# A change to a kernel

A Trainium2 kernel in Tile. Each change is traced through the code before it is run; then its result is given, and at the end why.

## The reference

~~~python
import math
import jax, jax.numpy as jnp
from jax import lax
import numpy as np
D_MODEL = 1024
BATCH = 1
SEQ = 1024
DEPTH = 1
CHUNK = 64
LEFT_CHUNKS = 8
BAND = (LEFT_CHUNKS + 1) * CHUNK
Q_BLOCK = 128
EPS = 1e-6
NEG = -1e30
A_HEADS = 8
A_HEAD_DIM = 64
A_WIDTH = A_HEADS * A_HEAD_DIM
REL_CLIP = 128
B_HEADS = 4
B_HEAD_DIM = 64
B_V_DIM = 2 * B_HEAD_DIM
B_QK_WIDTH = B_HEADS * 2 * B_HEAD_DIM
B_WIDTH = B_HEADS * B_V_DIM
T5_BUCKETS = 32
T5_MAX_DIST = 128
N_BRANCH = 2
D_FF = 2816
MIX_IN = 3 * A_WIDTH + 2 * B_QK_WIDTH + B_WIDTH + N_BRANCH * D_MODEL
SPLITS = list(np.cumsum([A_WIDTH, A_WIDTH, A_WIDTH, B_QK_WIDTH, B_QK_WIDTH, B_WIDTH]).tolist())
kernel_name = "hybrid_chunk_band_diff_attn_gated_macaron"
def rms_norm(x, g):
    xf = x.astype(jnp.float32)
    y = xf * lax.rsqrt(jnp.mean(xf * xf, axis=-1, keepdims=True) + EPS)
    return (y * g.astype(jnp.float32)).astype(x.dtype)
def swiglu_ffn(x, w_in, w_out):
    gate, up = jnp.split(x @ w_in, 2, axis=-1)
    return (jax.nn.silu(gate) * up) @ w_out
def t5_bucket(rel):
    nb = T5_BUCKETS // 2
    ret = jnp.where(rel > 0, nb, 0)
    n = jnp.abs(rel)
    max_exact = nb // 2
    nf = jnp.maximum(n, 1).astype(jnp.float32)
    large = max_exact + (jnp.log(nf / max_exact) / math.log(T5_MAX_DIST / max_exact)
                         * (nb - max_exact)).astype(jnp.int32)
    large = jnp.minimum(large, nb - 1)
    return ret + jnp.where(n < max_exact, n, large)
def chunked_band_attention(q, k, v, rel_table):
    b, s, h, d = q.shape
    nc = s // CHUNK
    qc = q.reshape(b, nc, CHUNK, h, d)
    pad = ((0, 0), (LEFT_CHUNKS * CHUNK, 0), (0, 0), (0, 0))
    kp = jnp.pad(k, pad).reshape(b, nc + LEFT_CHUNKS, CHUNK, h, d)
    vp = jnp.pad(v, pad).reshape(b, nc + LEFT_CHUNKS, CHUNK, h, d)
    kb = jnp.concatenate([kp[:, i:i + nc] for i in range(LEFT_CHUNKS + 1)], axis=2)
    vb = jnp.concatenate([vp[:, i:i + nc] for i in range(LEFT_CHUNKS + 1)], axis=2)
    sc = jnp.einsum('bcqhd,bckhd->bhcqk', qc, kb).astype(jnp.float32) * (d ** -0.5)
    qi = jnp.arange(CHUNK)[:, None]
    kj = jnp.arange(BAND)[None, :]
    rel = kj - LEFT_CHUNKS * CHUNK - qi
    bias = rel_table[:, jnp.clip(rel, -REL_CLIP, REL_CLIP) + REL_CLIP]
    sc = sc + bias[:, None].astype(jnp.float32)
    key_pos = (jnp.arange(nc)[:, None] - LEFT_CHUNKS) * CHUNK + jnp.arange(BAND)[None, :]
    sc = jnp.where((key_pos >= 0)[None, None, :, None, :], sc, NEG)
    p = jax.nn.softmax(sc, axis=-1).astype(v.dtype)
    o = jnp.einsum('bhcqk,bckhd->bcqhd', p, vb)
    return o.reshape(b, s, h * d)
def diff_attention(q, k, v, t5_table, lam, lambda_init, subln_g):
    b, s, h, _, d = q.shape
    nqb = s // Q_BLOCK
    qblocks = q.reshape(b, nqb, Q_BLOCK, h, 2, d).transpose(1, 0, 2, 3, 4, 5)
    key_pos = jnp.arange(s)
    key_chunk = key_pos // CHUNK
    scale = d ** -0.5
    def block(args):
        qblk, bi = args
        q_pos = bi * Q_BLOCK + jnp.arange(Q_BLOCK)
        sc = jnp.einsum('bqhrd,bkhrd->bhrqk', qblk, k).astype(jnp.float32) * scale
        bias = t5_table[:, t5_bucket(key_pos[None, :] - q_pos[:, None])]
        sc = sc + bias[None, :, None].astype(jnp.float32)
        allowed = key_chunk[None, :] <= (q_pos // CHUNK)[:, None]
        sc = jnp.where(allowed, sc, NEG)
        p = jax.nn.softmax(sc, axis=-1)
        attn = p[:, :, 0] - lam * p[:, :, 1]
        return jnp.einsum('bhqk,bkhe->bqhe', attn.astype(v.dtype), v)
    o = lax.map(block, (qblocks, jnp.arange(nqb)))
    o = o.transpose(1, 0, 2, 3, 4).reshape(b, s, h, 2 * d)
    o = rms_norm(o, subln_g) * (1.0 - lambda_init)
    return o.reshape(b, s, h * 2 * d)
def setup_inputs(seed: int = 0) -> dict:
    key = jax.random.key(seed)
    ks = jax.random.split(key, 24)
    def dense(k, shape, fan_in):
        return jax.random.normal(k, shape, jnp.float32) * (fan_in ** -0.5)
    def gain(k, shape):
        return 1.0 + 0.05 * jax.random.normal(k, shape, jnp.float32)
    L = DEPTH
    return {
        "x": jax.random.normal(ks[0], (BATCH, SEQ, D_MODEL), jnp.float32),
        "ffn1_norm": gain(ks[1], (L, D_MODEL)),
        "ffn1_w_in": dense(ks[2], (L, D_MODEL, 2 * D_FF), D_MODEL),
        "ffn1_w_out": dense(ks[3], (L, D_FF, D_MODEL), D_FF),
        "mix_norm": gain(ks[4], (L, D_MODEL)),
        "w_mix_in": dense(ks[5], (L, D_MODEL, MIX_IN), D_MODEL),
        "b_gate": 0.02 * jax.random.normal(ks[6], (L, N_BRANCH * D_MODEL), jnp.float32),
        "rel_bias_a": 0.1 * jax.random.normal(ks[7], (L, A_HEADS, 2 * REL_CLIP + 1), jnp.float32),
        "lambda_q1": 0.1 * jax.random.normal(ks[8], (L, B_HEAD_DIM), jnp.float32),
        "lambda_k1": 0.1 * jax.random.normal(ks[9], (L, B_HEAD_DIM), jnp.float32),
        "lambda_q2": 0.1 * jax.random.normal(ks[10], (L, B_HEAD_DIM), jnp.float32),
        "lambda_k2": 0.1 * jax.random.normal(ks[11], (L, B_HEAD_DIM), jnp.float32),
        "subln_g": gain(ks[12], (L, B_V_DIM)),
        "t5_bias": 0.1 * jax.random.normal(ks[13], (B_HEADS, T5_BUCKETS), jnp.float32),
        "w_branch_a": dense(ks[14], (L, A_WIDTH, D_MODEL), A_WIDTH),
        "w_branch_b": dense(ks[15], (L, B_WIDTH, D_MODEL), B_WIDTH),
        "w_o": dense(ks[16], (L, D_MODEL, D_MODEL), D_MODEL),
        "ffn2_norm": gain(ks[17], (L, D_MODEL)),
        "ffn2_w_in": dense(ks[18], (L, D_MODEL, 2 * D_FF), D_MODEL),
        "ffn2_w_out": dense(ks[19], (L, D_FF, D_MODEL), D_FF),
        "final_norm": gain(ks[20], (D_MODEL,)),
    }
def reference(x, ffn1_norm, ffn1_w_in, ffn1_w_out, mix_norm, w_mix_in, b_gate, rel_bias_a,
              lambda_q1, lambda_k1, lambda_q2, lambda_k2, subln_g, t5_bias,
              w_branch_a, w_branch_b, w_o, ffn2_norm, ffn2_w_in, ffn2_w_out, final_norm):
    b, s, _ = x.shape
    for li in range(DEPTH):
        x = x + 0.5 * swiglu_ffn(rms_norm(x, ffn1_norm[li]), ffn1_w_in[li], ffn1_w_out[li])
        u = rms_norm(x, mix_norm[li])
        proj = u @ w_mix_in[li]
        q_a, k_a, v_a, q_b, k_b, v_b, gate_logits = jnp.split(proj, SPLITS, axis=-1)
        y_a = chunked_band_attention(q_a.reshape(b, s, A_HEADS, A_HEAD_DIM),
                                     k_a.reshape(b, s, A_HEADS, A_HEAD_DIM),
                                     v_a.reshape(b, s, A_HEADS, A_HEAD_DIM),
                                     rel_bias_a[li])
        lambda_init = 0.8 - 0.6 * math.exp(-0.3 * li)
        lam = (jnp.exp(jnp.sum(lambda_q1[li].astype(jnp.float32) * lambda_k1[li].astype(jnp.float32)))
               - jnp.exp(jnp.sum(lambda_q2[li].astype(jnp.float32) * lambda_k2[li].astype(jnp.float32)))
               + lambda_init)
        y_b = diff_attention(q_b.reshape(b, s, B_HEADS, 2, B_HEAD_DIM),
                             k_b.reshape(b, s, B_HEADS, 2, B_HEAD_DIM),
                             v_b.reshape(b, s, B_HEADS, B_V_DIM),
                             t5_bias, lam, lambda_init, subln_g[li])
        g_a, g_b = jnp.split(jax.nn.sigmoid(gate_logits + b_gate[li]), 2, axis=-1)
        merged = g_a * (y_a @ w_branch_a[li]) + g_b * (y_b @ w_branch_b[li])
        x = x + merged @ w_o[li]
        x = x + 0.5 * swiglu_ffn(rms_norm(x, ffn2_norm[li]), ffn2_w_in[li], ffn2_w_out[li])
    return rms_norm(x, final_norm)
_drawn_inputs = setup_inputs
def setup_inputs(seed=0):
    import zlib
    import numpy as np
    out = dict(_drawn_inputs(seed))
    spreads = {}
    factors = {'b_gate': 8.0,
     'rel_bias_a': 8.0,
     'lambda_k1': 8.0,
     'lambda_q2': 8.0,
     'subln_g': 3.158,
     't5_bias': 2.675,
     'ffn2_norm': 3.146}
    for name, (base, spread) in spreads.items():
        noise = np.random.default_rng([zlib.crc32(name.encode()), seed]).standard_normal(out[name].shape)
        drawn = base * np.exp(spread * noise) if base else spread * noise
        out[name] = __import__('jax').numpy.asarray(drawn.astype(out[name].dtype))
    for name, factor in factors.items():
        out[name] = (out[name] * factor).astype(out[name].dtype)
    return out
~~~

## The kernel

This version passes the check below. Parts that the changes do not touch are left out, as marked.

~~~python
import math
from contextlib import ExitStack
import concourse.bass as bass
import concourse.tile as tile
from concourse import mybir
from concourse.masks import make_identity
from concourse._compat import with_exitstack
F32 = mybir.dt.float32
F32R = mybir.dt.float32r
AF = mybir.ActivationFunctionType
ALU = mybir.AluOpType
PSUM = bass.MemoryType.PSUM
DRAM = bass.MemoryType.DRAM
P = 128
S = 1024
D = 1024
NT = S // P
KT = D // P
HALF = 512
FF = 2816
NF = FF // P
NK = NF // 2
A_HEADS, A_DIM = 8, 64
B_HEADS, B_DIM = 4, 64
REL_CLIP = 128
EPS = 1e-6
BIG = 1e30
LAMBDA_INIT = 0.8 - 0.6 * math.exp(0.0)
QA, KA, VA, QB, KB, VB, GATE = 0, 512, 1024, 1536, 2048, 2560, 3072
# ... lines 30 to 37 left out
RAW, WU, TF, TT = 10, 10, 10, 3
WA = 640
EA = 768
WB = 1024
MIX = [n * 12 // 32 for n in range(32)] + [16]
HEADS = 5
SKEW = 32
EB = 1152
@with_exitstack
def hybrid_layer_kernel(ctx, tc, x, ffn1_norm, ffn1_w_in, ffn1_w_out, mix_norm, w_mix_in,
# ... lines 48 to 53 left out
    const = ctx.enter_context(tc.tile_pool(name="const", bufs=1))
    small = ctx.enter_context(tc.tile_pool(name="small", bufs=4))
    sb = ctx.enter_context(tc.tile_pool(name="sb", bufs=1))
    dram = ctx.enter_context(tc.tile_pool(name="dram", bufs=1, space=DRAM))
    def big(shape, name, dtype=F32R):
        return sb.tile(shape, dtype, tag="big", bufs=14, name=name)
    def raw_tile(shape, name="raw", dtype=F32):
        return sb.tile(shape, dtype, tag="raw", bufs=RAW, name=name)
    def unit(shape, name="unit"):
        return sb.tile(shape, F32R, tag="w", bufs=WU, name=name)
    def temp(shape, name="temp"):
        return sb.tile(shape, F32, tag="f", bufs=TF, name=name)
    def wtemp(shape, name, dtype=F32):
        return sb.tile(shape, dtype, tag="t", bufs=TT, name=name)
    def branch_unit(shape, name):
        return wtemp(shape, name, F32R)
    ident = const.tile([P, P], F32, name="ident")
    make_identity(nc, ident)
    junk = const.tile([P, D], mybir.dt.bfloat16, name="junk")
    neg_half = const.tile([P, 1], F32, name="neg_half")
    nc.vector.memset(neg_half, -0.5)
    def split(src, hi, lo, scale=None, on_pool=False):
        if scale is None:
            nc.scalar.copy(out=hi, in_=src)
        else:
            nc.scalar.activation(out=hi, in_=src, func=AF.Copy, scale=scale)
        h = hi.bitcast(F32)
        if scale is None:
            (nc.gpsimd if on_pool else nc.vector).tensor_tensor(out=lo, in0=src, in1=h, op=ALU.subtract)
        else:
            nc.vector.scalar_tensor_tensor(out=lo, in0=src, scalar=scale, in1=h,
                                           op0=ALU.mult, op1=ALU.subtract)
    def split_units(src, make=unit, on_pool=False):
        hi, lo = (make(list(src.shape), n) for n in ("whi", "wlo"))
        split(src, hi, lo, on_pool=on_pool)
        return hi, lo
    def add(out_, a, b, op=ALU.add):
        nc.vector.tensor_tensor(out=out_, in0=a, in1=b, op=op)
    def w_cols(w, c0, n, k0=0, nk=KT):
        return w.rearrange("(k p) f -> p k f", p=P)[:, k0:k0 + nk, c0:c0 + n]
    def load(src, tile_):
        nc.sync.dma_start(out=tile_, in_=src)
        return tile_
    def move(eng, dst, src):
        eng.dma_start(out=dst.bitcast(F32), in_=src.bitcast(F32))
    def mm3(ps, a, b, first, last, shared=False):
        nc.tensor.matmul(ps, a[0], b[0], start=first, stop=False, skip_group_check=shared)
        nc.tensor.matmul(ps, a[0], b[1], start=False, stop=False, skip_group_check=shared)
        nc.tensor.matmul(ps, a[1], b[0], start=False, stop=last, skip_group_check=shared)
    def load_gain(g, eng=nc.gpsimd):
        t = sb.tile([P, D], F32, tag="gain", bufs=1, name="gain")
        eng.dma_start(out=t, in_=g.partition_broadcast(P))
        return t
    def rsqrt(v, tag="r", bufs=4):
        r = small.tile([P, 1], F32, tag=tag, bufs=bufs, name="r")
        nc.gpsimd.tensor_tensor(out=r, in0=v, in1=neg_half, op=ALU.pow)
        return r
    def halves(xt):
        return [xt[:, :HALF], xt[:, HALF:]]
    def store_rows(dst, xt):
        for d in range(2):
            nc.sync.dma_start(out=dst[:, d * HALF:(d + 1) * HALF], in_=xt[d])
    PRODUCTS = (("A11", "B11", "q"), ("S1", "T1", "r"), ("A12", "B21", "s"), ("S2", "T2", "q"),
                ("S4", "B22", "r"), ("S3", "T3", "q"), ("A22", "N4", "q"))
    U_OPS = ("A11", "A12", "S1", "S2", "S3", "S4", "A22")
    def new_u(names):
        return {n: tuple(big([P, 4, HALF], f"{n}{c}") for c in "hl") for n in names}
    class Row:
        def __init__(self, x):
            self.x, self.ssq = x, small.tile([P, 2], F32, tag="rsq", bufs=10, name="rsq")
        def take(self, d=None):
            c = slice(0, D) if d is None else slice(d * HALF, (d + 1) * HALF)
            nc.scalar.activation(out=junk[:, :c.stop - c.start], in_=self.x[:, c], func=AF.Square, scale=D ** -0.5,
                                 accum_out=self.ssq[:, d or 0:(d or 0) + 1])
        def scale(self, gain):
            v = small.tile([P, 1], F32, tag="v", name="v")
            nc.vector.tensor_scalar(out=v, in0=self.ssq[:, 0:1], scalar1=EPS, scalar2=None, op0=ALU.add)
            nc.vector.scalar_tensor_tensor(out=self.x, in0=self.x, scalar=rsqrt(v), in1=gain,
                                           op0=ALU.mult, op1=ALU.mult)
        def take_right(self, gain):
            self.take(1)
            r = self.x[:, HALF:]
            add(r, r, gain[:, HALF:], ALU.mult)
        def scale_halves(self, gain):
            v = small.tile([P, 1], F32, tag="v", name="v")
            nc.vector.scalar_tensor_tensor(out=v, in0=self.ssq[:, 0:1], scalar=EPS, in1=self.ssq[:, 1:2],
                                           op0=ALU.add, op1=ALU.add)
            r = rsqrt(v)
            left, right = halves(self.x)
            nc.scalar.activation(out=right, in_=right, func=AF.Copy, scale=r)
            nc.vector.scalar_tensor_tensor(out=left, in0=left, scalar=r, in1=gain[:, :HALF],
                                           op0=ALU.mult, op1=ALU.mult)
    def put(u, name, t, rows, ps):
        tr = ps.tile([P, 4, P], F32, tag="tr", bufs=2, name="tr")
        for k in range(4):
            nc.tensor.transpose(tr[:, k, :], rows[:, k * P:(k + 1) * P], ident)
        split(tr, *(v[:, :, t * P:(t + 1) * P] for v in u[name]))
    def norm0(t, row0, u, ps):
        for d, name in enumerate(("A11", "A12")):
            put(u, name, t, halves(row0.x)[d], ps)
    def norm1a(t, row0, row1, u, ps):
        (a11, a12), (a21, a22) = halves(row0.x), halves(row1.x)
        s1 = temp([P, HALF], "s1")
        add(s1, a21, a22)
        add(a21, a11, a21, ALU.subtract)
        put(u, "S1", t, s1, ps)
        add(a11, s1, a11, ALU.subtract)
        add(a12, a12, a11, ALU.subtract)
        put(u, "S2", t, a11, ps)
        put(u, "S4", t, a12, ps)
    def norm1b(t, row1, u, ps):
        put(u, "S3", t, halves(row1.x)[0], ps)
        put(u, "A22", t, halves(row1.x)[1], ps)
    def weight_ops(blocks, shape):
        t = {}
        def diff(name, a, b):
            t[name] = wtemp(shape, name)
            add(t[name], a, b, ALU.subtract)
            return t[name]
        def get(name):
            if name == "T1":
                diff("T1", blocks["B12"], blocks["B11"])
            elif name == "T2":
                diff("T2", blocks["B22"], t["T1"])
            elif name == "T3":
                diff("T3", blocks["B22"], blocks["B12"])
            elif name == "N4":
                diff("N4", blocks["B21"], t["T2"])
            return split_units(t[name] if name in t else blocks[name])
        return get
    class Combine:
        def __init__(self, ps, shape, sink):
            self.ps, self.shape, self.sink, self.held, self.chains = ps, shape, sink, {}, {}
            self.spill = False
        def acc(self, m):
            name = "p" if self.spill and m == 0 else PRODUCTS[m][2]
            first = name not in self.chains
            if first:
                n = math.prod(self.shape[1:])
                full = self.ps.tile([P, HALF], F32, tag="mm", bufs=6, name="prod")[:, :n]
                self.chains[name] = (full if len(self.shape) == 2 else
                                     full.rearrange("p (a b) -> p a b", a=self.shape[1]))
            return self.chains[name], first
        def after(self, m, p):
            def hold(name):
                self.held[name] = temp(self.shape, name)
                nc.scalar.copy(out=self.held[name], in_=p)
            def give(name, th, blk):
                h = self.held[name]
                add(h, p, h)
                self.sink(th, blk, h)
            if self.spill and m == 0:
                hold("p1")
            elif self.spill and m < 4:
                name, args = (None, ("c22",), ("c11", 0, 0), ("c12",))[m][0], ((0, 0) if m == 2 else None)
                self.held[name] = temp(self.shape, name)
                add(self.held[name], p, self.held["p1"])
# ... lines 211 to 214 left out
            elif m in (0, 1, 3):
                hold(("c11", "c22", None, "c12")[m])
            elif m == 2:
                give("c11", 0, 0)
# ... lines 219 to 223 left out
    def flush():
        while later:
            later.pop()()
    class Pair:
        def __init__(self, w, c1, c2, u, ps, sink, spill=False):
            self.w, self.c, self.u = w, (c1, c2), u
            self.sums = Combine(ps, [P, HALF], sink)
            self.todo = list(range(len(PRODUCTS)))
            self.spill = spill
            self.sums.spill = spill
        def product(self, m, get):
            an, bn, _ = PRODUCTS[m]
            w = get(bn)
            acc, first = self.sums.acc(m)
            for k in range(4):
                mm3(acc, [v[:, k, :] for v in w], [v[:, k, :] for v in self.u[an]],
                    first and k == 0, k == 3, not first)
            self.sums.after(m, acc)
        def load(self, n):
            return load(w_cols(self.w, self.c[n], P), raw_tile([P, KT, P]))
        def head(self):
            r1 = self.load(0)
            get = weight_ops({"B11": r1[:, :4], "B21": r1[:, 4:]}, [P, 4, P])
            for m in (0, 2):
                self.product(m, get)
                self.todo.remove(m)
        def rest(self):
            r1, r2 = (self.load(n) for n in range(2))
            get = weight_ops({"B11": r1[:, :4], "B21": r1[:, 4:], "B12": r2[:, :4], "B22": r2[:, 4:]},
                             [P, 4, P])
            for n, m in enumerate(self.todo[:-1]):
                self.product(m, get)
                if n == 0:
                    flush()
            later.append(lambda: self.product(self.todo[-1], get))
    def run_all(gen):
        for _ in gen:
            pass
    def ffn_in(w_in, u, ps, extra=None):
        silu, hid = [], {}
        def put(name, i, src):
            nc.sync.dma_start(out=h_ops[name][i], in_=src)
# ... lines 266 to 301 left out
        for p in pairs[:HEADS]:
            p.head()
            yield
        for j, p in enumerate(pairs):
            if j < HEADS:
                keeps[j][0, 0] = load(begun[j], temp([P, HALF], "gb"))
            if extra and j in (5, 8, 11, 14):
                with tc.issue_after(silu[-1].ins):
                    next(extra, None)
            p.rest()
    OUT = {"P1": ("A11", "B11", "q", 0, 0), "P2": ("A12", "B21", "s", 0, 0), "P3": ("S4", "B22", "r", 0, 1),
           "P4": ("A22", "N4", "q", 1, 0), "P5": ("S1", "T1", "r", 1, 1), "P6": ("S2", "T2", "q", 0, 1),
           "P7": ("S3", "T3", "q", 1, 1)}
    FFN_ORDER = ("P1", "P5", "P6", "P3", "P7", "P2", "P4")
    WO_ORDER = ("P1", "P2", "P6", "P5", "P3", "P7", "P4")
    FFN_LOADS = {(0, 0): (("B11", 0, 8),), (0, 1): (("B11", 8, 11), ("B12", 0, 4)),
# ... lines 318 to 320 left out
    WO_LOADS = {(0, 0): (("B11", 0, 4), ("B21", 0, 4), ("B12", 0, 4), ("B22", 0, 4))}
    def out_projection(w_out, operand, order, loads, scale, x_src, x_dst, ps,
# ... lines 323 to 326 left out
        steps = []
        rows, whole = [[[None, None] for _ in range(4)] for _ in range(2)], [None] * 4
        def load_block(name, i0, i1):
            n = 2 if name == "B11" else 4
            for j0 in range(i0, i1, n):
                r = min(n, i1 - j0)
                b = raw_tile([P, 2, HALF], name) if n == 2 else big([P, 4, HALF], name, F32)
                nc.sync.dma_start(out=b[:, :r], in_=wv[int(name[1]) - 1][
                    :, j0:j0 + r, (int(name[2]) - 1) * HALF:int(name[2]) * HALF])
                for i in range(r):
                    blocks[name, j0 + i] = b[:, i, :]
# ... lines 338 to 350 left out
        def prepare(th, dh):
            for t in range(4):
                if th:
                    whole[t] = whole[t] or raw_tile([P, D], "xc")
                    rows[1][t] = halves(whole[t])
                elif t % 2 == 0 and rows[0][t][1 - dh] is None:
                    xu = big([P, 2, 2, HALF], "x", F32)
                    for n in range(4):
                        rows[0][t + n // 2][n % 2] = xu[:, n // 2, n % 2, :]
                load(x_src[4 * th + t][:, dh * HALF:(dh + 1) * HALF], rows[th][t][dh])
        for m, name in enumerate(order):
# ... lines 362 to 364 left out
            if first:
                banks[chain] = [ps.tile([P, HALF], F32, tag=tag, bufs=n, name="po") for tag, n in
# ... lines 367 to 400 left out
    def drams(n, shape, name, dtype=F32):
        return [dram.tile(shape, dtype, name=f"{name}{i}") for i in range(n)]
    def stored(name, i, c=slice(0, HALF)):
        if name != "A11":
            return load(h_ops[name][i][:, c], temp([P, c.stop - c.start], "ha"))
        if i % 4 == 0:
            stored.tile = big([P, 4, HALF], "ha", F32)
        return load(h_ops[name][i], stored.tile[:, i % 4, :])
    def renorm(x_dst, gain, u, ps, projection, extra_heads=0):
        row0, row1 = [], []
        def early():
            u.update(new_u(("A11", "A12")))
            for t in range(4):
                row0.append(Row(load(x_dst[t], raw_tile([P, D], "xt"))))
            for t in range(4):
                row0[t].take()
                row0[t].scale(gain)
                norm0(t, row0[t], u, ps)
        def mid(rows):
            for t in range(4):
                row1.append(Row(rows[t]))
                nc.sync.dma_start(out=x_dst[4 + t][:, HALF:], in_=rows[t][:, HALF:])
                row1[t].take_right(gain)
        def late(rows):
            u.update(new_u(("S1", "S2", "S4")))
            for t in range(4):
# ... lines 427 to 429 left out
                for _ in range(1 + extra_heads * (t == 0)):
                    next(projection, None)
                norm1a(t, row0[t], row1[t], u, ps)
            next(projection, None)
            u.update(new_u(("S3", "A22")))
            for t in range(4):
# ... lines 436 to 447 left out
    diag_a = dram.tile([A_HEADS, SKEW, EA], F32, name="diag_a")
    diag_b = dram.tile([B_HEADS, SKEW, EB], F32, name="diag_b")
    rows = lambda a: [a[t * P:(t + 1) * P, :] for t in range(NT)]
    gsub = const.tile([P, 1], F32, name="gsub")
    bg = const.tile([P, 16], F32, name="bg")
    neg_lam = const.tile([P, 1], F32, name="neg_lam")
    lams = []
    def setup(ps):
        def stage(shape, name):
            return sb.tile(shape, F32, tag="gain", bufs=1, name=name)
        def negate(dst, src):
            nc.gpsimd.tensor_scalar(out=dst, in0=src, scalar1=-1.0, scalar2=None, op0=ALU.mult)
        for q, k in ((lambda_q1, lambda_k1), (lambda_q2, lambda_k2)):
            qk = []
            for v in (q, k):
                vt = small.tile([P, B_DIM], F32, tag="lv", bufs=2, name="lv")
                nc.gpsimd.dma_start(out=vt, in_=v[0].partition_broadcast(P))
                qk.append(vt)
            dot = small.tile([P, 1], F32, tag="dot", name="dot")
            nc.vector.tensor_tensor_reduce(out=qk[0], in0=qk[0], in1=qk[1], scale=1.0, scalar=0.0,
                                           op0=ALU.mult, op1=ALU.add, accum_out=dot)
            lams.append(dot)
        nc.gpsimd.dma_start(out=gsub, in_=subln_g[0].rearrange("(p o) -> p o", o=1))
        nc.gpsimd.tensor_scalar(out=gsub, in0=gsub, scalar1=1.0 - LAMBDA_INIT, scalar2=None, op0=ALU.mult)
        bg_rows = stage([16, P], "bg_rows")
        nc.gpsimd.dma_start(out=bg_rows, in_=b_gate[0].rearrange("(j p) -> j p", p=P))
        trb = ps.tile([P, 4, P], F32, tag="tr", bufs=2, name="trb")
        nc.tensor.transpose(trb[:, 0, :16], bg_rows, ident[:16, :16])
        nc.vector.tensor_copy(out=bg, in_=trb[:, 0, :16])
        def spread(src, heads, n):
            return bass.AP(src.tensor, src.offset, [[n, heads], [0, P // heads], [1, n]])
        def write_rows(diag, heads, length, src, e0, e1):
            r = P // heads
            for c in range(SKEW // r):
                nc.gpsimd.dma_start(out=diag[:, c * r:(c + 1) * r, e0:e1], in_=src)
        yield
        ea = stage([P, EA], "ea")
        n_clip = EA - (2 * REL_CLIP + 1)
        nc.gpsimd.dma_start(out=ea[:, n_clip:], in_=spread(rel_bias_a[0], A_HEADS, 2 * REL_CLIP + 1))
        negate(ea[:, n_clip:], ea[:, n_clip:])
        nc.gpsimd.tensor_copy(out=ea[:, :n_clip], in_=ea[:, n_clip:n_clip + 1].to_broadcast([P, n_clip]))
        write_rows(diag_a, A_HEADS, EA, ea, 0, EA)
        yield
        tb = small.tile([P, 32], F32, tag="tb", bufs=1, name="tb")
        nc.gpsimd.dma_start(out=tb, in_=spread(t5_bias, B_HEADS, 32))
        for e0, e1 in ((0, EB - HALF), (EB - HALF, EB)):
            eb = stage([P, EB - HALF], "eb")
            for lo, hi, b in T5_RUNS:
                i0, i1 = max(lo + 1023, e0), min(hi + 1024, e1)
                if i0 < i1:
                    negate(eb[:, i0 - e0:i1 - e0], tb[:, b:b + 1].to_broadcast([P, i1 - i0]))
            write_rows(diag_b, B_HEADS, EB, eb[:, :e1 - e0], e0, e1)
            yield
    with tc.tile_pool(name="ps1", bufs=1, space=PSUM) as ps:
        u = new_u(U_OPS)
        gain = load_gain(ffn1_norm[0], nc.scalar)
        ffn1 = ffn_in(ffn1_w_in[0], u, ps, setup(ps))
        row0, row1 = [], []
        for t in range(4):
            row0.append(Row(load(rows(x)[t], raw_tile([P, D], "xt"))))
            row0[t].take()
            row0[t].scale(gain)
            norm0(t, row0[t], u, ps)
        for t in range(4):
            next(ffn1, None)
            row1.append(Row(load(rows(x)[4 + t], raw_tile([P, D], "xt"))))
            row1[t].take()
            row1[t].scale(gain)
            norm1a(t, row0[t], row1[t], u, ps)
        next(ffn1, None)
        for t in range(4):
            norm1b(t, row1[t], u, ps)
        run_all(ffn1)
        u2 = {}
        def project_v(br, c0):
            rw = [load(w_cols(w_mix, c0, HALF, 2 * r, 2), raw_tile([P, 2, HALF])) for r in range(4)]
            gets = [weight_ops({"B11": rw[q][:, :, :256], "B12": rw[q][:, :, 256:],
                                "B21": rw[2 + q][:, :, :256], "B22": rw[2 + q][:, :, 256:]},
                               [P, 2, 256]) for q in range(2)]
            def make_sink(a):
                def sink(th, blk, ap):
                    for s in range(2):
                        o = sb.tile([P, HALF], F32R, tag="f", bufs=TF, name="vo")
                        if br == 0:
                            hi = bass.AP(o.tensor, o.offset, [o.ap[0], [256, 2], [192, 2], [1, 64]])
                            lo = bass.AP(o.tensor, o[:, 64:65].offset, [o.ap[0], [256, 2], [64, 2], [1, 64]])
                            src = ap[:, s, :].rearrange("p (a b d) -> p a b d", a=2, b=2)
                        else:
                            hi, lo = (o.rearrange("p (h c d) -> p h c d", h=2, c=2)[:, :, c, :] for c in range(2))
                            src = ap[:, s, :].rearrange("p (h d) -> p h d", h=2)
                        split(src, hi, lo)
                        t = 4 * th + 2 * a + s
                        move(nc.sync, v_d[br][t * P:(t + 1) * P, blk * HALF:(blk + 1) * HALF], o)
                return sink
            ch = [Combine(ps, [P, 2, 256], make_sink(a)) for a in range(2)]
            for ms in ((0, 1), (2, 3), (4, 5), (6,)):
                ops = {}
                for a in range(2):
                    for m in ms:
                        an, bn, _ = PRODUCTS[m]
                        if a == 0:
                            ops[m] = [g(bn) for g in gets]
                        acc, first = ch[a].acc(m)
                        for s in range(2):
                            c = slice((2 * a + s) * P, (2 * a + s + 1) * P)
                            for k in range(4):
                                mm3(acc[:, s, :], [v[:, k, c] for v in u2[an]],
                                    [v[:, k % 2, :] for v in ops[m][k // 2]],
                                    first and s == 0 and k == 0, k == 3, not (first and s == 0))
                        ch[a].after(m, acc)
        def qk_sink(n):
            def sink(th, blk, ap):
                hi = sb.tile([P, HALF], F32R, tag="f", bufs=TF, name="qkh")
                own = (th, blk) != (1, 0)
                lo = ap if own else temp([P, HALF], "qkl")
                split(ap, hi, lo, scale=-0.125 if blk == 0 else None)
                lo = lo.bitcast(F32R)
                for c, v in enumerate((hi, lo)):
                    move(nc.sync, (k_d if blk else q_d)[n][c, :, th * HALF:(th + 1) * HALF], v)
            return sink
        def gate_sink(j):
            def sink(th, blk, ap):
                dst = ap if (th, blk) != (1, 0) else temp([P, HALF], "sig")
                nc.scalar.activation(out=dst, in_=ap, func=AF.Sigmoid, bias=bg[:, KT * blk + j:KT * blk + j + 1])
                nc.sync.dma_start(out=g_d[KT * blk + j][:, th * HALF:(th + 1) * HALF], in_=dst)
            return sink
        def mixer_in():
            pairs = []
            for n in range(8):
                q0, k0 = (QA, KA) if n < 4 else (QB, KB)
                pairs.append(Pair(w_mix, q0 + (n % 4) * P, k0 + (n % 4) * P, u2, ps, qk_sink(n)))
            pairs += [Pair(w_mix, GATE + j * P, GATE + D + j * P, u2, ps, gate_sink(j), j < 2) for j in range(KT)]
            for p in pairs[8:15]:
                p.head()
                yield
            for n, p in enumerate(pairs[10:15] + pairs[8:10] + pairs[:8] + pairs[15:]):
                p.rest()
                if n in (10, 11):
                    flush()
                    project_v(n - 10, (VA, VB)[n - 10])
        gain = load_gain(mix_norm[0])
        mix = mixer_in()
        out_projection(ffn1_w_out[0], stored, FFN_ORDER, FFN_LOADS, 0.5, rows(x), x_mid, ps,
                       *renorm(x_mid, gain, u2, ps, mix, 2))
        run_all(mix)
        flush()
    ys, last_y = [], []
    with tc.tile_pool(name="ps2", bufs=1, space=PSUM) as ps:
        e1, e2 = (small.tile([P, 1], F32, tag="le", bufs=2, name="le") for _ in range(2))
        nc.scalar.activation(out=e1, in_=lams[0], func=AF.Exp)
        nc.scalar.activation(out=e2, in_=lams[1], func=AF.Exp)
        nc.vector.tensor_tensor(out=e2, in0=e2, in1=e1, op=ALU.subtract)
        nc.vector.tensor_scalar(out=neg_lam, in0=e2, scalar1=-LAMBDA_INIT, scalar2=None, op0=ALU.add)
        def load_qkv(n):
            qs, ks, kl = (big([P, 2, S], name) for name in ("qs", "ks", "kl"))
            for c in range(2):
                half = slice(64 * c, 64 * c + 64)
                move(nc.sync, qs[half], q_d[n][c].rearrange("(h p) s -> p h s", p=64))
                for v, kt in enumerate((ks, kl)):
                    move(nc.sync, kt[half], k_d[n][v].rearrange("(h p) s -> p h s", p=64))
            vt = big([P, NT, 256], "vt")
            move(nc.sync, vt, v_d[n // 4].rearrange("(t p) c -> p t c", p=P)[:, :, (n % 4) * 256:(n % 4 + 1) * 256])
            return qs, ks, kl, vt
        def scores(qkv, h, i, k0, w):
            qs, ks, kl, _ = qkv
            n = 1 if w <= HALF else 2
            wc = w // n
            sc = ps.tile([P, 2, HALF], F32, tag="sc", bufs=2, name="sc")
            c = slice(i * P, (i + 1) * P)
            for m in range(n):
                kc = slice(k0 + m * wc, k0 + (m + 1) * wc)
                nc.tensor.matmul(sc[:, m, :wc], qs[:, h, c], ks[:, h, kc], start=True, stop=False)
                nc.tensor.matmul(sc[:, m, :wc], qs[:, h, c], kl[:, h, kc], start=False, stop=True)
            return sc[:, :n, :wc], n
        def softmax(sc, n, nb, dst, rs):
            mn = small.tile([P, 1], F32, tag="mn", name="mn")
            d3 = dst.rearrange("p (n w) -> p n w", n=n)
            nc.vector.tensor_tensor_reduce(out=d3, in0=sc, in1=nb.rearrange("p (n w) -> p n w", n=n),
                                           scale=1.0, scalar=3e38, op0=ALU.add, op1=ALU.min, accum_out=mn)
            nc.scalar.activation(out=dst, in_=dst, func=AF.Exp, bias=mn, scale=-1.0, accum_out=rs)
        def transpose_p(blocks):
            pt = ps.tile([P, 4, P], F32, tag="pt", bufs=2, name="pt")
            for b, p in enumerate(blocks):
                nc.tensor.transpose(pt[:, b, :], p, ident)
            return split_units(pt[:, :len(blocks), :].rearrange("p b q -> p (b q)"))
        def bias_rows(dst, diag, h, length, w):
            nc.gpsimd.memset(dst[:64, w - 64:], BIG)
            if diag is diag_a:
                nc.gpsimd.memset(dst[64:, :64], BIG)
            for p in range(0, P, SKEW):
                c0, c1 = (0, w - 64) if p < 64 else (64 if diag is diag_a else 0, w)
                nc.sync.dma_start(out=dst[p:p + SKEW, c0:c1],
                                  in_=bass.AP(diag.tensor, diag.offset + h * SKEW * length + P - 1 - p + c0,
                                              [[length - 1, SKEW], [1, c1 - c0]]))
        def run(jobs):
            live = []
            for job in list(jobs) + [None] * 4:
                if callable(job):
                    job()
                    continue
                for g in [job] + live[::-1] if job else live[::-1]:
                    next(g, None)
                live = (live + [job] if job else live)[-4:]
        def jobs_a(pr):
            ctx_ = {}
            def begin():
                ctx_["nb"] = big([P, 2, S], "nb", F32)
                for hh in range(2):
                    bias_rows(ctx_["nb"][:, hh, :WA], diag_a, 2 * pr + hh, EA, WA)
                ctx_["qkv"] = load_qkv(pr)
            def job(sb_, h):
                qkv, nb = (ctx_[n] for n in ("qkv", "nb"))
                vt = qkv[3]
                i0, i1 = 2 * sb_, 2 * sb_ + 1
                first = [max(0, i - 4) for i in (i0, i1)]
                slots = [(kb, s) for kb in range(first[1], i0 + 1) for s in range(2)]
                if first[0] < first[1]:
                    slots.append((first[0], 0))
                slots.append((i1, 1))
                pms = []
                for s, i in enumerate((i0, i1)):
                    w = (i - first[s] + 1) * P
                    sc, n = scores(qkv, h, i, first[s] * P, w)
                    pm = raw_tile([P, D], "pm")[:, :w]
                    rs = small.tile([P, 1], F32, tag="rs", name="rs")
                    softmax(sc, n, nb[:, h, WA - w:WA], pm, rs)
                    ri = small.tile([P, 1], F32, tag="ri", name="ri")
                    nc.vector.reciprocal(out=ri, in_=rs)
                    nc.gpsimd.tensor_tensor(out=pm, in0=pm, in1=ri.to_broadcast([P, w]), op=ALU.mult)
                    pms.append(pm)
                yield
                yield
                pts = []
                for u0 in range(0, len(slots), 4):
                    pts.append(transpose_p([pms[s][:, (kb - first[s]) * P:(kb - first[s] + 1) * P]
                                            for kb, s in slots[u0:u0 + 4]]))
                yield
                pv = ps.tile([P, 256], F32, tag="pv", bufs=2, name="pv")
                b = 0
                while b < len(slots):
                    kb, s = slots[b]
                    nq = 2 if b + 1 < len(slots) and slots[b + 1][0] == kb else 1
                    o = (b % 4) * P
                    for c in range(2):
                        nc.tensor.matmul(pv[:, s * P:(s + nq) * P], vt[:, kb, 128 * h:128 * h + 128],
                                         pts[b // 4][c][:, o:o + nq * P], start=(b == 0 and c == 0),
                                         stop=(b + nq == len(slots) and c == 1))
                    b += nq
                if h == 0:
                    ctx_["ysum"] = temp([P, 256], "ysum")
                ysum = ctx_["ysum"]
                rh, rl = slice(64 * h, 64 * h + 64), slice(64 - 64 * h, 128 - 64 * h)
                nc.scalar.copy(out=ysum[rh, :], in_=pv[rl, :])
                nc.vector.tensor_tensor(out=ysum[rh, :], in0=pv[rh, :], in1=ysum[rh, :], op=ALU.add)
                if h == 1:
                    y = sb.tile([P, 2, 256], F32R, tag="f", bufs=TF, name="ya")
                    split(ysum, y[:, 0, :], y[:, 1, :], on_pool=True)
                    move(nc.sync, y_d[pr][:, :, sb_ * 256:(sb_ + 1) * 256], y)
            return begin, [job(sb_, h) for sb_ in range(4) for h in range(2)]
        def load_y(n):
            ys.append(big([P, 2, S], "y"))
            move(nc.sync, ys[-1], y_d[n])
        def branch_a():
            for jj in range(KT // 2):
                wr = load(w_cols(w_branch_a[0], jj * 256, 256, 0, 4), sb.tile([P, 4, 256], F32, tag="gain", bufs=1, name="wa"))
                for j in (2 * jj, 2 * jj + 1):
                    w = split_units(wr[:, :, (j % 2) * P:(j % 2 + 1) * P], branch_unit)
                    for n in range(2):
                        c = slice(n * HALF, (n + 1) * HALF)
                        gl = load(g_d[j][:, c], temp([P, HALF], "gl"))
                        pb = ps.tile([P, HALF], F32, tag="pv", bufs=2, name="pb")
                        for k in range(4):
                            mm3(pb, [v[:, k, :] for v in w], [ys[k][:, v, c] for v in range(2)], k == 0, k == 3)
                        nc.vector.tensor_tensor(out=gl, in0=pb, in1=gl, op=ALU.mult)
                        nc.sync.dma_start(out=ta_d[j][:, c], in_=gl)
                        yield
        def jobs_b(hb, filler):
            ctx_ = {}
            def begin():
                if hb % 2 == 0:
                    nbs.append(big([P, 2, S], "nb", F32))
                    for hh in range(2):
                        bias_rows(nbs[-1][:, hh, :], diag_b, hb + hh, EB, WB)
                ctx_["nb"] = nbs[-1][:, hb % 2, :]
                ctx_["qkv"] = load_qkv(4 + hb)
            def job(i):
                qkv, nb = (ctx_[n] for n in ("qkv", "nb"))
                vt = qkv[3]
                w = (i + 1) * P
                pr, rs = [], []
                for r in range(2):
                    sc, n = scores(qkv, r, i, 0, w)
                    pm = raw_tile([P, WB], "pm")[:, :w]
                    s_ = small.tile([P, 1], F32, tag="rs", name="rs")
                    softmax(sc, n, nb[:, WB - w:], pm, s_)
                    pr.append(pm)
                    rs.append(s_)
                r1, r2 = (small.tile([P, 1], F32, tag="ri", name="ri") for _ in range(2))
                nc.vector.reciprocal(out=r1, in_=rs[0])
                nc.vector.reciprocal(out=r2, in_=rs[1])
                nc.vector.scalar_tensor_tensor(out=r2, in0=r2, scalar=neg_lam, in1=rs[0],
                                               op0=ALU.mult, op1=ALU.mult)
                nc.vector.scalar_tensor_tensor(out=pr[0], in0=pr[1], scalar=r2, in1=pr[0],
                                               op0=ALU.mult, op1=ALU.add)
                yield
                yield
                pts = []
                for b0 in range(0, i + 1, 4):
                    pts.append(transpose_p([pr[0][:, b * P:(b + 1) * P] for b in range(b0, min(b0 + 4, i + 1))]))
                if hb > 1:
                    next(filler, None)
                yield
                pv = ps.tile([P, 256], F32, tag="pv", bufs=2, name="pv")
                for kb in range(i + 1):
                    c = slice((kb % 4) * P, (kb % 4 + 1) * P)
                    pt = pts[kb // 4]
                    nc.tensor.matmul(pv, pt[0][:, c], vt[:, kb, :], start=kb == 0, stop=False)
                    nc.tensor.matmul(pv[:, 0:P], pt[1][:, c], vt[:, kb, 0:P], start=False, stop=kb == i)
                o1 = temp([P, P], "o1")
                nc.scalar.activation(out=o1, in_=pv[:, P:], func=AF.Copy, scale=r1)
                o2 = temp([P, P], "o2")
                nc.scalar.activation(out=o2, in_=pv[:, :P], func=AF.Copy, scale=r1)
                nc.gpsimd.tensor_tensor(out=o1, in0=o1, in1=o2, op=ALU.add)
                sq = temp([P, P], "sq")
                v = small.tile([P, 1], F32, tag="v", name="v")
                nc.vector.tensor_tensor_reduce(out=sq, in0=o1, in1=o1, scale=1.0 / P, scalar=EPS,
                                               op0=ALU.mult, op1=ALU.add, accum_out=v)
                dg = small.tile([P, P], F32, tag="dg", bufs=2, name="dg")
                nc.gpsimd.tensor_tensor(out=dg, in0=ident, in1=rsqrt(v).to_broadcast([P, P]), op=ALU.mult)
                yield
                tr = ps.tile([P, 4, P], F32, tag="pt", bufs=2, name="try")
                nc.tensor.matmul(tr[:, 0, :], o1, dg, start=True, stop=True)
                c = slice(i * P, (i + 1) * P)
                if hb == 3:
                    if i == 0:
                        last_y.append(big([P, 2, S], "y"))
                    y = last_y[0][:, :, c]
                else:
                    y = sb.tile([P, 2, P], F32R, tag="f", bufs=TF, name="yb")
                split(tr[:, 0, :], y[:, 0, :], y[:, 1, :], scale=gsub)
                if hb < 3:
                    move(nc.sync, y_d[4 + hb][:, :, c], y)
            return begin, [job(i) for i in range(NT)]
        nbs = []
        filler = branch_a()
        a, b = [jobs_a(pr) for pr in range(4)], [jobs_b(hb, filler) for hb in range(4)]
        loads = {(0, 0): (a[0], b[0]), (0, 4): (a[1],), (1, 0): (b[1],), (1, 4): (a[2],), (2, 4): (a[3],), (3, 2): (b[2],)}
        jobs, mixed = [], b[0][1] + b[1][1]
        for pr in range(4):
            for n, job in enumerate(a[pr][1]):
                jobs += [l[0] for l in loads.get((pr, n), ())] + [job]
                done = 8 * pr + n + 1
                want = MIX[done]
                while 16 - len(mixed) < want:
                    jobs.append(mixed.pop(0))
        jobs += [lambda n=n: load_y(n) for n in range(4)] + b[2][1][:2] + [b[3][0]] + b[2][1][2:]
        jobs += b[3][1][:4] + [lambda n=n: load_y(n) for n in range(4, 7)] + b[3][1][4:]
        run(jobs)
        ys.extend(last_y)
        for _ in filler:
            pass
    with tc.tile_pool(name="ps3", bufs=1, space=PSUM) as ps:
        mo = {n: big([P, 4, HALF], f"m{n}", F32) for n in U_OPS}
        for jj in range(KT // 2):
            wr = load(w_cols(w_branch_b[0], jj * 256, 256, 0, 4), raw_tile([P, 4, 256]))
            for odd in range(2):
                j = 2 * jj + odd
                w = split_units(wr[:, :, odd * P:(odd + 1) * P], branch_unit)
                for th in range(2):
                    c = slice(th * HALF, (th + 1) * HALF)
                    gl = load(g_d[KT + j][:, c], temp([P, HALF], "gl"))
                    ta = load(ta_d[j][:, c], temp([P, HALF], "tA"))
                    pb = ps.tile([P, HALF], F32, tag="mm", bufs=6, name="pb")
                    for k in range(4):
                        mm3(pb, [v[:, k, :] for v in w], [ys[4 + k][:, v, c] for v in range(2)], k == 0, k == 3)
                    nc.vector.tensor_tensor(out=gl, in0=pb, in1=gl, op=ALU.mult)
                    if (odd, th) == (0, 1):
                        a21 = ta
                    else:
                        m = mo["A12" if odd and not th else "A22" if odd else "A11"][:, jj, :]
                    add(a21 if (odd, th) == (0, 1) else m, gl, ta)
            a11, a12, a22, s1, s2, s3, s4 = (mo[n][:, jj, :] for n in ("A11", "A12", "A22", "S1", "S2", "S3", "S4"))
            add(s1, a21, a22)
            add(s2, s1, a11, ALU.subtract)
            nc.gpsimd.tensor_tensor(out=s3, in0=a11, in1=a21, op=ALU.subtract)
            nc.gpsimd.tensor_tensor(out=s4, in0=a12, in1=s2, op=ALU.subtract)
        gain = load_gain(ffn2_norm[0])
        u3 = {}
        ffn2 = ffn_in(ffn2_w_in[0], u3, ps)
        out_projection(w_o[0], lambda n, i, c=slice(0, HALF): mo[n][:, i, c], WO_ORDER, WO_LOADS, 1.0, x_mid, x_mix, ps,
                       *renorm(x_mix, gain, u3, ps, ffn2))
        run_all(ffn2)
        gain_f = load_gain(final_norm)
        def finish2(t, row):
            nc.sync.dma_start(out=out[t * P:(t + 1) * P, :], in_=row.x)
        row1 = []
        def early2():
            for t in range(4):
                row = Row(load(x_part[t], raw_tile([P, D], "xt")))
                row.take()
                row.scale(gain_f)
                finish2(t, row)
        def mid2(rows):
            for t in range(4):
                row1.append(Row(rows[t]))
                row1[t].take_right(gain_f)
        def late2(rows):
            for t in range(4):
                row1[t].take(0)
                row1[t].scale_halves(gain_f)
                finish2(4 + t, row1[t])
        out_projection(ffn2_w_out[0], stored, FFN_ORDER, FFN_LOADS, 0.5, x_mix, x_part, ps,
                       early2, mid2, late2, True)
_INS = ['x', 'ffn1_norm', 'ffn1_w_in', 'ffn1_w_out', 'mix_norm', 'w_mix_in', 'b_gate', 'rel_bias_a',
        'lambda_q1', 'lambda_k1', 'lambda_q2', 'lambda_k2', 'subln_g', 't5_bias', 'w_branch_a',
        'w_branch_b', 'w_o', 'ffn2_norm', 'ffn2_w_in', 'ffn2_w_out', 'final_norm']
_OUTS = [((1, S, D), 'float32')]
def kernel(**inputs):
    import numpy as _np
    import concourse.bacc as _bacc
    import concourse.tile as _tile
    from concourse import mybir as _mybir
    from concourse.bass_utils import run_bass_kernel_spmd as _run
    nc = _bacc.Bacc("TRN2", target_bir_lowering=False, num_devices=1)
    arrays, args = {}, []
    for name in _INS:
        a = _np.ascontiguousarray(inputs[name])
        arrays[f"in_{name}_dram"] = a
        args.append(nc.dram_tensor(f"in_{name}_dram", a.shape, _mybir.dt.from_np(a.dtype), kind="ExternalInput").ap())
    for i, (shape, dtype) in enumerate(_OUTS):
        dt = _mybir.dt.from_np(_np.dtype(dtype))
        args.append(nc.dram_tensor(f"out_{i}_dram", shape, dt, kind="ExternalOutput").ap())
    with _tile.TileContext(nc, schedule_with_timeline_sim=True) as tc:
        hybrid_layer_kernel(tc, *args)
    r = _run(nc, [arrays], core_ids=[0])
    got = tuple(r.results[0][f"out_{i}_dram"] for i in range(len(_OUTS)))
    return got[0]
~~~

## The check

Each version is built for the chip and then run in the instruction-level simulator with its race detector on. The run must end, and the outputs must be finite and agree with the reference within bounds. A version can fail by a data race, a semaphore race, a deadlock, NaN or inf, wrong values, a read of memory that it has not written, or a refusal by the build. The simulator fills memory that was never written with NaN and refuses most reads of bytes that still belong to an earlier tile. Tile gives a tile its slot at its first write; tiles of one tag take their slots in the order in which the code first writes them, while other ready work may be reordered; a deadlock over slots is found when the kernel is built.

## Change 1, to the kernel above

~~~diff
--- before.py
+++ after.py
@@ -641,13 +641,13 @@
                                               [[length - 1, SKEW], [1, c1 - c0]]))
         def run(jobs):
             live = []
-            for job in list(jobs) + [None] * 4:
+            for job in list(jobs) + [None] * 5:
                 if callable(job):
                     job()
                     continue
                 for g in [job] + live[::-1] if job else live[::-1]:
                     next(g, None)
-                live = (live + [job] if job else live)[-4:]
+                live = (live + [job] if job else live)[-5:]
         def jobs_a(pr):
             ctx_ = {}
             def begin():
@@ -775,6 +775,7 @@
                 dg = small.tile([P, P], F32, tag="dg", bufs=2, name="dg")
                 nc.gpsimd.tensor_tensor(out=dg, in0=ident, in1=rsqrt(v).to_broadcast([P, P]), op=ALU.mult)
                 yield
+                yield
                 tr = ps.tile([P, 4, P], F32, tag="pt", bufs=2, name="try")
                 nc.tensor.matmul(tr[:, 0, :], o1, dg, start=True, stop=True)
                 c = slice(i * P, (i + 1) * P)
~~~

### Trace

1. The hunks.
 - `[None] * 4` becomes `[None] * 5`: one more drain tick in `run`.
 - `[-4:]` becomes `[-5:]`: one more live generator kept per tick.
 - A second `yield` follows the `dg` product in `jobs_b`. The `tr` matmul (tag "pt", bufs=2), `y` (tag "f", or "big" for `last_y`) and the move to `y_d[4 + hb]` shift one tick later. `o1` ("f") and `dg` (bufs=2) live longer.

2. Does every generator finish? A job gets one `next` as `[job]`, then one per tick while in `live`, so 1+5 = 6. The b stages are: 0 scores, 1 empty, 2 transposes, 3 pv through dg, 4 empty, 5 tr and move. That is six. The last job, `b[3][1][7]`, gets stage 0 and then five None ticks, so it reaches stage 5. An a job ends at its fourth `next`; further calls return the default of `next(g, None)`. Counts close.

3. Can `dg` deadlock with two slots? With consecutive b jobs n, n+1, n+2, tick t+5 traces, newest first: n+3 stage 2, n+2 stage 3 (a third `dg`), n+1 stage 4, n stage 5 (the matmul reading `dg` of n). So the third `dg` write needs a matmul that stands later in the code. That matmul needs its `tr` slot, in "pt" order after the transposes of n+3. Those need `pr[0]` of n+3 and "w" slots, freed by pv matmuls of n+1. None of these reads `dg` of n+2. Other ready work may pass a blocked write, so the printed lines give a delay and no cycle.

4. Can "f" (10 slots) run out? Held across ticks are `o1` of n, n+1 and n+2, perhaps `ysum`, and `y` tiles awaiting their DMA. `o2` and `sq` free soon after use, and `gl` after its store. The "pt" and "w" chains that release `o1` of n do not need `o1` of n+2. No cycle appears here either.

5. Does the `last_y` allocation change its place in "big"? `b[3][1][0]` is four ticks ahead of `b[3][1][4]`, and `load_y(4..6)` is called before that tick. Stage 4 (old) and stage 5 (new) both come after the three loads. The order is the same.

6. Who writes `y_d` before `load_y` reads it? The job list is `b[2][1][2:]`, then `b[3][1][:4]`, then `load_y(n) for n in range(4, 7)`, then `b[3][1][4:]`. A callable runs at once, `job(); continue`, with no tick. Call the tick of `b[2][1][7]` tick 0:
 - tick 1, `b[3][1][0]`: stage 1
 - tick 2, `b[3][1][1]`: stage 2
 - tick 3, `b[3][1][2]`: stage 3
 - tick 4, `b[3][1][3]`: stage 4
 - then `load_y(4)`, `load_y(5)`, `load_y(6)`
 - tick 5, `b[3][1][4]`: stage 5

 Before the change stage 4 held `move(nc.sync, y_d[4 + hb][:, :, c], y)`, so the final block was written just ahead of the loads. Now stage 4 is the empty yield and the move for hb=2, i=7 is traced at tick 5.

7. Which bytes? `y_d[6][:, :, 896:1024]`, both hi and lo. `load_y(6)` does `move(nc.sync, ys[-1], y_d[n])` over the whole tile. Can dependency tracking repair the order? It follows code order: the load precedes the store, so the store merely waits for the load. The load depends on blocks 0 to 6 only; `b[2][1][6]` reaches stage 5 at tick 4, in time. The definition of `y_d` is left out, but no other printed line writes that block.

8. What of the other loads? `y_d[4]` and `y_d[5]` come from hb 0 and 1, whose jobs end before any b[2] job starts. `load_y(0..3)` follows five mixed b jobs after the last a job, which needs three ticks. All complete.

9. Where do the bytes go? `ys[6]` feeds `mm3(pb, ..., [ys[4 + k][:, v, c] ...])` with k=2. Columns 896:1024 lie in th=1, so `pb`, `gl`, `a21` and A22 are hit, then the residual and the output rows of the last token block.

10. Weighing: the slot questions of steps 3 and 4 close without a cycle. The early load of `y_d[6]` is certain on every schedule, because code order fixes it. There is no race, since read and later write are ordered. The never-written DRAM block is filled with NaN, and NaN should show in that load or in the products after it. An unwritten-read report is the near alternative label for the same fault.

Verdict before the run: it produces NaN or inf (chance of passing: 4 in 100).

### Result

The version produced NaN or inf.

~~~text
NonfiniteError: y6_223 has 32768 nan elements, 12.5%
~~~

## Trying a fix

Steps 6 and 7 found this fault. `y6_223` has 32768 NaN of 128*2*1024 elements, or 12.5%: 128*2*128 is the block `y_d[6][:, :, 896:1024]`. The added `yield` is kept; `load_y(6)` has to follow the tick of `b[3][1][4]`.

~~~diff
--- before.py
+++ after.py
@@ -803,5 +803,5 @@
                     jobs.append(mixed.pop(0))
         jobs += [lambda n=n: load_y(n) for n in range(4)] + b[2][1][:2] + [b[3][0]] + b[2][1][2:]
-        jobs += b[3][1][:4] + [lambda n=n: load_y(n) for n in range(4, 7)] + b[3][1][4:]
+        jobs += b[3][1][:5] + [lambda n=n: load_y(n) for n in range(4, 7)] + b[3][1][5:]
         run(jobs)
         ys.extend(last_y)
~~~

With five b[3] jobs ahead, `b[2][1][7]` reaches stage 5 and stores its block before the loads are traced. `b[3][1][0]` is then at stage 4, so `last_y` is still first written after the three "big" tiles. Slot counts stay the same, and the `load_qkv` tiles of hb=2 are last read at its stage 3. A hidden second fault among the longer-lived `dg` and "f" tiles is a small risk, since the failing version already built and ran to this load. Chance of passing: 94 in 100.

The patched version passed the check.

The run confirms that one more job ahead of the loads ends the NaN, with both `yield` lines kept; the patched version was not run on a chip. Reading `y6_223` as `y_d[6]` is likely, since its allocation is left out. The patch cures the fault. It starts three loads a job later, though only `load_y(6)` needed it; that one alone could have been moved.

## Why change 1 failed

The order of the job list decides the case. A callable is traced at once, while a store waits for its job's stage, and Tile follows dependencies in code order: a load cannot wait for a store that is traced after it. The rule comes from the code and Tile's tracking; the runs bear it out. Before the change the move fell in the last tick ahead of the loads.

Not run on a chip: the same program order would read whatever DRAM held there and give wrong values, so harm follows from the code.

The trace in hindsight. The forecast before the first run was right. Steps 6 and 7 decided it.

Step 8 is false in "whose jobs end before any b[2] job starts": `b[1][1][7]` is the last mixed job and ends at its sixth `next`, while `b[2][1][0]` starts one tick after it began. It still ends well before `load_y(5)`, so that check closes.

Step 9 is incomplete at "the output rows of the last token block": those rows are hit, but `add(s2, s1, a11, ALU.subtract)` would also carry the NaN into S2, and P6 feeds output block (0, 1), so rows 384:512 would suffer too.

Steps 3 and 4 closed slot cycles by argument. The patched version keeps the same generators, slot counts and order of first writes in "big" (`last_y` is still written after `load_y(6)`), and it built and passed, which settles both doubts for that version.

To carry over. When a `yield` is added before the store in a software-pipelined job, recount the ticks from the last producing job to every load placed as a callable in the job list: Tile's tracking cannot make a load wait for a store that the code traces after it.
